# A change to a kernel

A Trainium2 kernel in raw Bass. Each change is traced through the code before it is run; then its result is given, and at the end why.

## The inputs

From the reference program:

~~~python
D_MODEL = 1024
BATCH = 1
SEQ = 256
DEPTH = 2
CTX_LEN = 256
GRID_W = 64
EPS = 1e-6
N_MOD = 9
D_FF = 2816
FNET_GROUPS = 4
FNET_GROUP_DIM = 128
FNET_DIM = FNET_GROUPS * FNET_GROUP_DIM
NA_HEADS = 8
NA_HEAD_DIM = 64
NA_DIM = NA_HEADS * NA_HEAD_DIM
NA_KH = 8
NA_KW = 16
AB_IN_DIM = FNET_DIM + 3 * NA_DIM
AB_OUT_DIM = FNET_DIM + NA_DIM
MLA_HEADS = 8
MLA_NOPE = 128
MLA_ROPE = 64
MLA_V = 128
MLA_Q_RANK = 384
MLA_KV_RANK = 128
MLA_IN_DIM = MLA_Q_RANK + MLA_KV_RANK + MLA_ROPE
ROPE_BASE = 10000.0
Q_BLOCK = 128
N_EVEN = (DEPTH + 1) // 2
N_ODD = DEPTH // 2
DEPTH_2 = 1
ATTN_GROUPS = ((128, 1), (512, 4), (2048, 16))
N_ATTN_GROUPS = 3
HEADS_PER_GROUP = 8
HEAD_DIM_A = 64
ATTN_GROUP_WIDTH = HEADS_PER_GROUP * HEAD_DIM_A
ATTN_QKV_WIDTH = N_ATTN_GROUPS * ATTN_GROUP_WIDTH
DN_HEADS = 8
DN_HEAD_DIM = 128
DN_WIDTH = DN_HEADS * DN_HEAD_DIM
CONV_WIDTH = 4
CHUNK = 64
N_EXPERT_GROUPS = 4
EXPERTS_PER_GROUP = 4
N_EXPERTS = N_EXPERT_GROUPS * EXPERTS_PER_GROUP
def setup_inputs(seed=0):
    out = dict(first_inputs(seed))
    for name, value in second_inputs(seed + 1).items():
        if name != "x":
            out[name + "_2"] = value
    return out
def setup_inputs(seed=0):
    import zlib
    import numpy as np
    out = dict(_drawn_inputs(seed))
    spreads = {}
    factors = {'norm_g': 3.672,
     'ab_rpb': 8.0,
     'mla_g_q': 8.0,
     'mla_g_kv': 8.0,
     'q_norm_2': 5.176,
     'k_norm_2': 8.0,
     'dn_out_norm_2': 2.88,
     'b_router_group_2': 5.364,
     'b_router_expert_2': 8.0,
     'norm_ple_2': 18.278}
    for name, (base, spread) in spreads.items():
        noise = np.random.default_rng([zlib.crc32(name.encode()), seed]).standard_normal(out[name].shape)
        drawn = base * np.exp(spread * noise) if base else spread * noise
        out[name] = __import__('jax').numpy.asarray(drawn.astype(out[name].dtype))
    for name, factor in factors.items():
        out[name] = (out[name] * factor).astype(out[name].dtype)
    return out
~~~

## The kernel

This version passes the check below. Parts that the changes do not touch are left out, as marked.

~~~python
from contextlib import ExitStack, contextmanager
import numpy as np
import concourse.bass as bass
from concourse import mybir
F32 = mybir.dt.float32
F32R = mybir.dt.float32r
ALU = mybir.AluOpType
ACT = mybir.ActivationFunctionType
AX = mybir.AxisListType
P = 128
D = 1024
KT = D // P
SEQ = 256
TOK = 2 * SEQ
QT = SEQ // P
# ... lines 16 to 20 left out
NEG = -1e30
# ... lines 22 to 46 left out
FIRST, COUNT, READS = {}, {}, {}
_u, _r = 0, (1, 1, 1, 1)
for _name, _n, _, _g in STREAM:
# ... lines 50 to 84 left out
def host_constants():
    i = np.arange(P)
    eye = np.eye(P)
    half = (i[:, None] // 64 == i[None, :] // 64).astype(float)
# ... lines 89 to 109 left out
    add = [np.where(o, 0.0, NEG) for o in ok]
# ... lines 111 to 113 left out
    up = np.where(i[None, :] >= i[:, None], 0.0, NEG)
# ... lines 115 to 129 left out
def chunk_maker(inputs):
# ... lines 131 to 139 left out
    def up(g, u):
        a = np.stack([fm(g), fm(u)], 1)
        return np.ascontiguousarray(a).reshape(-1, P, UNIT)
    def down(w):
        a = fm(w)
        n, _, kt, _ = a.shape
# ... lines 146 to 151 left out
    def pack(w, per):
        a = fm(w)
        n, _, kt, _ = a.shape
# ... lines 155 to 181 left out
def host_inputs(inputs):
    f = {k: np.asarray(v) for k, v in inputs.items()}
    cols = lambda v: v.reshape(-1, P).T
# ... lines 185 to 199 left out
    bias = np.where(inside, f["ab_rpb"][0][:, ri, ci], np.float32(NEG))
    bias = bias.reshape(8, QT, P, SEQ).transpose(2, 0, 1, 3)
    tall = lambda w: w.reshape(KT, P, -1).transpose(1, 0, 2).reshape(P, -1)
    w_small = np.concatenate([tall(f["w_in_2"][0][:, 8704:8720]), tall(np.concatenate(
# ... lines 204 to 206 left out
    out.update(params=np.concatenate([params[n] for n, _ in PARAMS], 1), x_t=x, bias=bias,
               ple=feat(f["p_2"][0, 0]), w_small=w_small)
    return {k: np.ascontiguousarray(v) for k, v in out.items()}
PHASES = ["ada", "ffn0", "mixer_a", "ffn1", "ffn2", "mla", "ffn3", "final", "attn_b", "delta", "merge", "moe", "ple"]
def build_program(nc, dram, out, last_phase="ple"):
    ctx = ExitStack()
    phases = PHASES[:PHASES.index(last_phase) + 1]
    with ctx:
        def sb(name, shape, dt=F32):
            return ctx.enter_context(nc.sbuf_tensor(name, shape, dt))
        def sem(name):
            return ctx.enter_context(nc.semaphore(name))
# ... lines 219 to 221 left out
        wlo = [sb(f"wlo{s}", [P, UNIT], F32R) for s in range(SLOTS)]
        H = KT * TOK
        A = FF_TILES * TOK
        h_at = nc.sbuf_base
        h_all = sb("h_all", [P, 2 * H], F32R)
        a_at = nc.sbuf_base
        a_all = sb("a_all", [P, 2 * A], F32R)
        assert h_at % 32 == 0 and a_at == h_at + 8 * H and nc.sbuf_base == a_at + 8 * A
        base = sb("base", [P, 3 * P])
        par = sb("par", [P, NPAR])
        gbuf = [sb(f"gbuf{j}", [P, TOK]) for j in range(2)]
        std = [sb(f"std{j}", [P, TOK]) for j in range(2)]
        sqb = gbuf
        small_hi, small_lo = sb("small_hi", [P, 288], F32R), sb("small_lo", [P, 288], F32R)
# ... lines 236 to 242 stand in the diff
        hwork = nc.alloc_sbuf_tensor_at("hwork", [P, 2 * H], F32, offset=h_at)
        def W(at, *shape):
            n = int(np.prod(shape))
            return view(work[:, at:at + n], shape)
        def R(at, *shape):
            n = int(np.prod(shape))
            return view(a_all[:, at:at + n], shape)
        def view(ap, shape):
            if len(shape) == 1:
                return ap
            if len(shape) == 2:
                return ap.rearrange("p (a b) -> p a b", a=shape[0])
            return ap.rearrange("p (a b c) -> p a b c", a=shape[0], b=shape[1])
        h_hi, h_lo = (view(h_all[:, j * H:(j + 1) * H], (KT, TOK)) for j in range(2))
# ... lines 257 to 263 left out
        lin = ctx.enter_context(nc.psum_tensor("lin", [P, 4, 512], F32))
# ... lines 265 to 268 left out
        units_done = sem("units_done")
        lin_read = [sem(f"lin_read{b}") for b in range(4)]
# ... lines 271 to 273 left out
        def S(name):
            if name not in made:
                made[name] = sem(name)
            return made[name]
        A_U, A_Q, A_K, A_V = (j * 2048 for j in range(4))
        A_DFT, A_BIAS, A_FV, A_P, A_PT, A_CAT = 8192, 9472, 13568, 14592, 15616, 16640
        M_CQ, M_CKV, M_KR, M_QR = 0, 768, 1280, 1792
        M_CQH, M_CQL, M_CKH, M_CKL = 2816, 3584, 4352, 4864
        M_KRR, M_QRR, M_QN, M_KN, M_V, M_P, M_PT, M_ROPE, M_O = (
            5376, 5888, 6912, 8960, 13056, 17152, 18176, 19200, 19840)
        B_QK, B_V, B_BANDS, B_P, B_PT, B_OA = 0, 6144, 9216, 10368, 11904, 13440
        OA_HI, OA_LO = 20480, 21504
        D_CV, D_Z, D_A, D_T, D_TT, D_Q1, D_AT, D_TMP = 0, 6144, 8192, 10240, 12288, 14336, 16384, 18432
        C_GATE, C_M, C_MH, C_ML, OB_HI, OB_LO = 10240, 14336, 16384, 18432, 0, 2048
        h_wide = view(hwork[:, 0:H], (KT, TOK))
        def delta_table(n):
            return h_wide[:, n // 2, SEQ + (n % 2) * P:SEQ + (n % 2 + 1) * P]
        def softmax_items(kind):
            items = []
            for h in range(8):
                half, t2 = slice(64 * (h % 2), 64 * (h % 2) + 64), h // 2
                for qt in range(QT):
                    q0 = qt * P
                    if kind == "window":
                        q, k, v = W(A_Q, 4, TOK), W(A_K, 4, TOK), W(A_V, 4, 512)
                        bias = W(A_BIAS, 8, QT * SEQ)[:, h, qt * SEQ:(qt + 1) * SEQ]
# ... lines 300 to 346 left out
        NORMS = {
            "ffn0": (0, TOK, "load"), "mixer_a": (1, TOK, "down0"), "ffn1": (2, TOK, "ab_out"),
            "ffn2": (3, TOK, "down1"), "mla": (4, TOK, "down2"), "ffn3": (5, SEQ, "mla_o"),
            "final": (6, SEQ, "down3"), "attn_b": (7, SEQ, "final"), "moe": (8, SEQ, "b_out"),
            "ple": (9, SEQ, "exp_down"),
        }
        def squares_of(phase):
            return W(4096, KT, TOK) if NORMS[phase][2] in ("ab_out", "mla_o", "b_out") else h_wide
        def norm_gain(phase, k, s):
            if phase in ("ffn0", "mixer_a", "ffn1", "ffn2", "mla", "ffn3"):
# ... lines 357 to 362 stand in the diff
            return 12 if stage.startswith("down") else 16 if stage == "exp_down" else 4
        def width(stage, j):
            return 6 * P if stage.startswith("down") and j % 3 == 2 else SIZES[stage]
        beta, alpha, minus_abs, soft, decay_rate, gate = (
            view(small[:, 32:48], (2, 8)), view(small[:, 48:64], (2, 8)), view(small[:, 64:80], (2, 8)),
            view(small[:, 80:96], (2, 8)), small[:, 96:104], view(small[:, 112:128], (2, 8)))
        cum, minus_cum, tail, grown, minus_grown = (
            view(small[:, 128:144], (2, 8)), view(small[:, 144:160], (2, 8)), small[:, 160:168],
            small[:, 168:176], small[:, 176:184])
        v_rows = view(hwork[:, H:2 * H], (KT, TOK))[:, :, SEQ:TOK]
# ... lines 373 to 379 left out
        def scalar_delta(act, group_norm):
            with act.Fori(0, 6) as i:
                for j in range(4):
                    act.wait_ge(lin_read[j], i + READS["b_conv"][j] + 1)
                    act.activation(wide(W(D_CV, 24, SEQ)[:, bass.ds(i * 4 + j, 1)]), gbuf[j % 2][:, 0:SEQ], ACT.Silu)\
                        .then_inc(S("conv_done"), 1)
            with act.Fori(0, 2) as i:
                for j in range(4):
                    act.wait_ge(units_done, i * 4 + FIRST["b_z"] + j + 1)
                    act.activation(wide(W(D_Z, 8, SEQ)[:, bass.ds(i * 4 + j, 1)]), lin[:, j, 0:SEQ], ACT.Silu)\
                        .then_inc(lin_read[j], 1)
# ... lines 391 to 410 left out
            for m in range(4 * LEVELS):
# ... lines 412 to 414 left out
                act.activation(W(D_Q1, 2, 512)[:, m % 2], lin[:, m % 2], ACT.Copy).then_inc(S("q1_read"), 1)
            act.wait_ge(S("delta_o_read"), 4)
            group_norm("delta_out")
        def vector_delta(dve, own, link, parts, begin, through, split, group_norm):
            def conv_turn(i, j):
# ... lines 420 to 425 left out
                dve.wait_ge(units_done, i * 4 + FIRST["b_conv"] + j + 1)
# ... lines 427 to 433 left out
                ins.then_inc(lin_read[j], 1)
# ... lines 435 to 441 left out
            dve.scalar_tensor_tensor(minus_abs, alpha, -1.0, alpha, ALU.mult, ALU.min).then_inc(S("alpha_ready"), 1)
# ... lines 443 to 450 left out
            dve.tensor_tensor(tail, pair[0][:, 1, 16:24], cum[:, 0], ALU.subtract).then_inc(S("cum_ready"), 1)
            dve.wait_ge(S("grown_ready"), 1)
            link(dve.scalar_tensor_tensor(minus_grown, grown, -1.0, beta[:, 1], ALU.mult, ALU.mult))
            for r in range(6):
                dve.wait_ge(S("turn_full"), r + 1)
                for c in range(4):
                    h, n = (2 * r + c // 2, c % 2) if r < 4 else (4 * (r - 4) + c, 0)
                    dst = v_rows[:, h, n * P:(n + 1) * P] if r < 4 else k_tail[:, h]
# ... lines 459 to 461 left out
            dve.wait_ge(S("delta_tables_in"), 16)
            four = lambda ap: ap.unsqueeze(1).broadcast_to([P, 4, P])
            for bt in range(4):
# ... lines 465 to 478 left out
                dve.tensor_tensor(q, q, view(gbuf[bt % 2][:, 0:SEQ], (2, P)), ALU.mult).then_inc(S("products_read"), 1)
# ... lines 480 to 482 left out
            for t in range(4 * LEVELS + 1):
                if t < 4 * LEVELS:
# ... lines 485 to 487 left out
                    dve.tensor_tensor(W(D_TMP + 512 * (t % 2), 4, P), lower[:, 4 * bt:4 * bt + 4],
                                      four(delta_table(3 + level)), ALU.mult).then_inc(S("level_ready"), 1)
# ... lines 490 to 536 left out
        def vector_moe(dve, own, link):
# ... lines 538 to 540 left out
            dve.wait_ge(S("desc_in"), 16)
# ... lines 542 to 553 left out
            dve.tensor_tensor(r_exp, gl, b4(gmax), ALU.subtract).then_inc(S("router_step"), 1)
# ... lines 555 to 565 left out
            dve.tensor_tensor(e2, m2, m1, ALU.subtract).then_inc(S("router_step"), 1)
# ... lines 567 to 580 left out
        def load_unit(sp, stage, i, j):
# ... lines 582 to 587 left out
            elif FIRST[stage] < SPLIT0 or (isinstance(i, int) and u < SPLIT0 + SLOTS):
                sp.wait_ge(units_done, u - SLOTS + 1)
# ... lines 590 to 612 left out
        PHASE_STAGES = {
            "ada": ["ada"], "ffn0": ["up0", "down0"], "mixer_a": ["ab_uqk", "ab_v", "ab_out"],
            "ffn1": ["up1", "down1"], "ffn2": ["up2", "down2"],
            "mla": ["mla_in", "mla_uq", "mla_uk", "mla_uv", "mla_o"], "ffn3": ["up3", "down3"], "final": [],
            "attn_b": ["b_qk", "b_v"], "delta": ["b_conv", "b_z", ], "merge": ["b_gates", "branch_a", "branch_b", "b_out"],
            "moe": ["exp_up", "exp_down"], "ple": ["ple_gate", "ple_w"],
        }
        @block.sync
        def _(sp):
            for name, dst in (("params", par[:, :]), ("c_base", base[:, :])):
                sp.dma_start(dst, dram[name]).then_inc(S("params_in"), 16)
            sp.dma_start(x[:, :, :], dram["x_t"]).then_inc(S("x_in"), 16)
            for ph in phases:
                for stage in PHASE_STAGES[ph]:
# ... lines 627 to 650 stand in the diff
            item = [0]
            group = [0]
            squares = [0]
            def done_here(ins):
                act.wait_ge(act_own, own.inc(ins))
            def norm(ph):
                n, cols, src = NORMS[ph]
                for k in range(KT):
                    if src == "load":
# ... lines 660 to 683 stand in the diff
                    act.wait_ge(units_done, i * 4 + FIRST[stage] + j + 1)
                    act.activation(place(i * 4 + j), lin[:, b, 0:cols], func, scale=scale).then_inc(lin_read[b], 1)
                n = COUNT[stage] // 4
                if n > 1:
                    with act.Fori(0, n) as i:
# ... lines 689 to 693 left out
            def ffn(stage, cols):
                with act.Fori(0, COUNT[stage] // 4) as i:
                    for j in range(2):
                        g = 2 * j
                        act.wait_ge(units_done, i * 4 + FIRST[stage] + g + 1)
                        act.wait_ge(inner_ready, i * 2 + INNER[stage] + j + 1)
                        act.activation(gbuf[j][:, 0:cols], lin[:, g, 0:cols], ACT.Silu).then_inc(lin_read[g], 1)
            def group_norm(kind):
                items = group_norms(kind)
                buf = {}
                def square(n):
                    for src in items[n][0]:
# ... lines 706 to 708 left out
                        act.activation(sqb[q % 2][:, 0:src.shape[1]], src, ACT.Square).then_inc(S("group_sq"), 1)
                        squares[0] += 1
                def root(n):
                    sources, _, inv, _ = items[n]
                    cols = sources[0].shape[1]
                    g = group[0]
                    act.wait_ge(S("group_summed"), buf[n])
# ... lines 716 to 722 stand in the diff
                for n in range(len(items) + 1):
                    if n < len(items):
                        square(n)
                        buf[n] = squares[0]
                    if n:
                        root(n - 1)
            def softmaxes(kind, p_at, pt_at, p_len):
                items = softmax_items(kind)
                N = len(items)
                for t in range(N + 1):
                    if t < N:
                        _, cols, scale, _, _, _ = items[t]
# ... lines 735 to 738 left out
                        act.activation(W(p_at, 2, p_len)[:, t % 2, 0:cols], pair[t % 2].rearrange("p a b -> p (a b)")[:, 0:cols],
                                       ACT.Exp, bias=small[:, 16 + n % 2:17 + n % 2], scale=scale,
                                       accum_out=small[:, 18 + n % 2:19 + n % 2]).then_inc(S("exp_ready"), 1)
# ... lines 742 to 751 left out
            act.activation(cond[:, :, :], view(P_("cond"), (KT, 2)), ACT.Silu).then_inc(S("cond_ready"), 1)
            row = W(0, 2, 512)
            with act.Fori(0, 18) as i:
                for j in range(2):
                    act.wait_ge(units_done, i * 8 + 4 * j + 4)
                    act.wait_ge(S("ada_turned"), i * 2 + j + 1)
                    act.activation(row[0:2, j, :], lin[0:2, j, :], ACT.Copy).then_inc(lin_read[j], 1)
            for ph in phases:
# ... lines 760 to 763 left out
                if ph == "mixer_a":
                    copy_out("ab_uqk", TOK, lambda j: W(A_U, 12, TOK)[:, bass.ds(j, 1)].rearrange("p a t -> p (a t)"))
                    for b in range(4):
                        act.wait_ge(units_done, FIRST["ab_v"] + 4)
                        act.activation(W(A_V, 4, 512)[:, b], lin[:, b], ACT.Copy).then_inc(lin_read[b], 1)
# ... lines 769 to 775 left out
                if ph == "mla":
                    for j in range(5):
                        act.wait_ge(units_done, FIRST["mla_in"] + j + 1)
                        cols = SEQ if j < 3 else TOK
                        dst = W(M_CQ, 3, SEQ)[:, j] if j < 3 else W(M_CKV if j == 3 else M_KR, TOK)
                        act.activation(dst, lin[:, j % 4, 0:cols], ACT.Copy).then_inc(lin_read[j % 4], 1)
                    act.wait_ge(lin_read[0], READS["mla_in end"][0])
                    act.wait_ge(lin_read[3], READS["mla_in end"][3])
                    group_norm("mla")
                    for n in range(12):
                        act.wait_ge(units_done, FIRST["mla_uq"] + n // 2 + 1)
                        dst = W(M_QN, 8, SEQ)[:, n] if n < 8 else W(M_QR, 4, SEQ)[:, n - 8]
                        act.activation(dst, lin[:, n % 4, 0:SEQ], ACT.Copy).then_inc(lin_read[n % 4], 1)
                    for n in range(8):
                        act.wait_ge(units_done, FIRST["mla_uk"] + n // 4 + 1)
                        act.activation(W(M_KN, 8, TOK)[:, n], lin[:, n % 4], ACT.Copy).then_inc(lin_read[n % 4], 1)
                    for n in range(8):
                        act.wait_ge(units_done, FIRST["mla_uv"] + n // 4 + 1)
                        act.activation(W(M_V, 4, 1024)[:, n % 4, (n // 4) * 512:(n // 4 + 1) * 512], lin[:, n % 4],
                                       ACT.Copy).then_inc(lin_read[n % 4], 1)
                    softmaxes("mla", M_P, M_PT, 512)
                if ph == "attn_b":
                    copy_out("b_qk", SEQ, lambda j: W(B_QK, 24, SEQ)[:, bass.ds(j, 1)].rearrange("p a t -> p (a t)"))
                    for nb in range(3):
                        for tt in range(2):
                            b = 2 * (nb % 2) + tt
                            act.wait_ge(units_done, FIRST["b_v"] + 4 * nb + 4)
                            act.activation(W(B_V, QT, 1536)[:, tt, nb * 512:(nb + 1) * 512], lin[:, b], ACT.Copy)\
                                .then_inc(lin_read[b], 1)
# ... lines 805 to 819 left out
            act.dma_start(out, x[:, :, 0:out.shape[2]]).then_inc(S("out_done"), 16)
            act.wait_ge(S("out_done"), 16)
        @block.vector
        def _(dve):
            own = Tally(vec)
            item, group = [0], [0]
            def link(ins):
                dve.wait_ge(vec, own.inc(ins))
            def split(stage, i, j):
# ... lines 829 to 833 left out
                dve.wait_ge(units_done, u - SLOTS + 1)
# ... lines 835 to 862 left out
            def parts(hi, lo, src, sem_):
                link(dve.tensor_copy(hi, src))
                dve.tensor_tensor(lo, src, hi.bitcast(F32), ALU.subtract).then_inc(sem_, 1)
            def norm(ph):
# ... lines 867 to 892 stand in the diff
                experts = stage == "exp_up"
                dve.wait_ge(units_done, i * 4 + FIRST[stage] + j + 1)
                dve.wait_ge(lin_read[j - 1], i + READS[stage][j - 1] + 1)
                g = gbuf[p][:, 0:cols]
                if experts:
                    row = combine_rows[:, bass.ds(i, 1), :].rearrange("p a t -> p (a t)") if not isinstance(i, int) \
                        else combine_rows[:, i]
                    link(dve.tensor_tensor(g, g, row, ALU.mult))
                dve.tensor_tensor(g, g, lin[:, j, 0:cols], ALU.mult).then_inc(lin_read[j], 1)
                dve.wait_ge(lin_read[j], i + READS[stage][j] + 1)
                hi, lo = (e_hi, e_lo) if experts else (a_hi, a_lo)
                at = lambda v: (v[:, t, 0:cols] if isinstance(t, int)
                                else v[:, bass.ds(t, 1), 0:cols].rearrange("p a t -> p (a t)"))
                link(dve.tensor_copy(at(hi), g))
                dve.tensor_tensor(at(lo), g, at(hi).bitcast(F32), ALU.subtract).then_inc(inner_ready, 1)
# ... lines 908 to 914 left out
            def add_to_x(stage, j_unit, d, b, nth, scale_of, cols):
                dve.wait_ge(units_done, j_unit + 1)
# ... lines 917 to 923 left out
                ins.then_inc(lin_read[b], 1)
# ... lines 925 to 955 left out
            def softmaxes(kind, p_at, p_len):
                items = softmax_items(kind)
                N = len(items)
                for t in range(N + 2):
                    if t < N:
                        _, cols, scale, _, _, _ = items[t]
# ... lines 962 to 965 left out
                        m = small[:, 16 + n % 2:17 + n % 2]
                        link(dve.tensor_reduce(m, pair[t % 2].rearrange("p a b -> p (a b)")[:, 0:cols], AX.X, ALU.max))
                        dve.tensor_scalar(m, m, -scale, None, ALU.mult).then_inc(S("max_ready"), 1)
                    if 1 <= t <= N:
                        n, cols = item[0] + t - 1, items[t - 1][1]
                        dve.wait_ge(S("exp_ready"), n + 1)
                        r = small[:, 20 + n % 2:21 + n % 2]
                        link(dve.reciprocal(r, small[:, 18 + n % 2:19 + n % 2]))
                        p = W(p_at, 2, p_len)[:, (t - 1) % 2, 0:cols]
                        dve.tensor_scalar(p, p, r, None, ALU.mult).then_inc(S("probs_ready"), 1)
                    if t >= 2:
                        n, (_, _, _, _, dst, rows) = item[0] + t - 2, items[t - 2]
                        dve.wait_ge(S("o_full"), n + 1)
# ... lines 979 to 984 stand in the diff
            dve.sem_inc(inner_ready, 2)
            dve.sem_inc(S("mods_copied"), 2)
            flat = mods.rearrange("p a b -> p (a b)")
            with dve.Fori(0, 18) as i:
# ... lines 989 to 993 left out
            link(dve.tensor_tensor(mods[:, :, :], mods[:, :, :], P_("ada_b").unsqueeze(2).broadcast_to([P, 144, 2]), ALU.add))
            for layer in range(2):
                for n, m in enumerate((1, 4, 7)):
                    r = layer * 72 + m * 8
                    g = P_("norm_g")[:, (layer * 3 + n) * 8:(layer * 3 + n) * 8 + 8].unsqueeze(2).broadcast_to([P, 8, 2])
# ... lines 999 to 1002 left out
            for ph in phases:
                if ph.startswith("ffn"):
                    n = ph[3]
                    layer, m, cols = int(n) // 2, (2, 8)[int(n) % 2], TOK if ph != "ffn3" else SEQ
# ... lines 1007 to 1011 left out
                if ph == "mixer_a":
# ... lines 1013 to 1018 left out
                    for b in range(4):
                        dve.wait_ge(lin_read[b], READS["ab_v end"][b])
                    dve.tensor_scalar(W(A_Q, 2048), W(A_Q, 2048), NA_SCALE, None, ALU.mult).then_inc(S("na_q_ready"), 1)
# ... lines 1022 to 1032 left out
                if ph == "mla":
# ... lines 1034 to 1045 left out
                    dve.wait_ge(S("rope_in"), 16)
                    rope = W(M_ROPE, 640)
                    cos, sin = rope[:, P:P + SEQ], rope[:, P + SEQ:P + 2 * SEQ]
                    for b in range(4):
                        dve.wait_ge(lin_read[b], READS["mla_uq end"][b])
                    link(dve.tensor_copy(W(M_KRR, TOK)[:, SEQ:TOK], W(M_KR, TOK)[:, SEQ:TOK]))
                    for n in range(5):
                        src = W(M_QR, 4, SEQ)[:, n] if n < 4 else W(M_KR, TOK)[:, 0:SEQ]
                        dst = W(M_QRR, 4, SEQ)[:, n] if n < 4 else W(M_KRR, TOK)[:, 0:SEQ]
                        dve.wait_ge(S("rotated"), n + 1)
                        link(dve.tensor_tensor(dst, pair[0][:, n % 2, 0:SEQ], sin, ALU.mult))
                        dve.tensor_tensor(src, src, cos, ALU.mult).then_inc(S("rotated_read"), 1)
                        dve.wait_ge(S("rotated_read"), n + 1)
                        dve.tensor_tensor(dst, dst, src, ALU.add).then_inc(S("rope_done"), 1)
# ... lines 1060 to 1066 left out
                if ph == "attn_b":
                    begin("b_qk")
                    norm(ph)
                    dve.wait_ge(S("w_small_in"), 16)
# ... lines 1071 to 1080 left out
                if ph == "merge":
# ... lines 1082 to 1084 left out
                    for b in range(4):
                        dve.wait_ge(lin_read[b], READS["b_gates end"][b])
                    for n in range(8):
# ... lines 1088 to 1091 left out
                        dve.wait_ge(units_done, FIRST["branch_a"] + n // 2 + 1)
                        dve.tensor_tensor(W(C_M, 8, SEQ)[:, n], lin[:, n % 4, 0:SEQ], W(C_GATE, 16, SEQ)[:, n], ALU.mult)\
                            .then_inc(lin_read[n % 4], 1)
                    for n in range(8):
                        if n + LOOK < 8:
                            split("branch_b", (n + LOOK) // 4, (n + LOOK) % 4)
                        dve.wait_ge(units_done, FIRST["branch_b"] + n + 1)
                        t = W(C_GATE, 16, SEQ)[:, 8 + n]
                        dve.tensor_tensor(t, lin[:, n % 4, 0:SEQ], t, ALU.mult).then_inc(lin_read[n % 4], 1)
                        dve.wait_ge(lin_read[n % 4], READS["branch_b"][n % 4] + n // 4 + 1)
                        m = W(C_M, 8, SEQ)[:, n]
                        link(dve.tensor_tensor(m, m, t, ALU.add))
                    begin("b_out")
                    parts(R(C_MH, 2048), R(C_ML, 2048), W(C_M, 2048), S("merged_ready"))
                    out_stage("b_out", SEQ)
                if ph == "moe":
                    begin("exp_up")
                    norm(ph)
                    vector_moe(dve, own, link)
                    ffn_up("exp_up", SEQ)
                    begin("exp_down")
                    down("exp_down", SEQ)
                if ph == "ple":
# ... lines 1115 to 1120 stand in the diff
                            split("ple_gate", (j + LOOK) // 4, (j + LOOK) % 4)
                    begin("ple_w")
                    for b in range(4):
                        dve.wait_ge(lin_read[b], READS["ple_gate end"][b])
                    for n in range(8):
                        dve.wait_ge(units_done, FIRST["ple_w"] + n // 4 + 1)
                        t = W(8192, 8, SEQ)[:, n]
                        dve.tensor_tensor(t, lin[:, n % 4, 0:SEQ], t, ALU.mult).then_inc(lin_read[n % 4], 1)
                        dve.wait_ge(lin_read[n % 4], READS["ple_w"][n % 4] + n // 4 + 1)
                        link(dve.tensor_tensor(x[:, n, 0:SEQ], x[:, n, 0:SEQ], t, ALU.add))
            link(dve.tensor_copy(small[:, 22:23], eps[:, :]))
            dve.sem_inc(S("x_final"), 1)
        @block.tensor
        def _(pe):
            item, group, squares = [0], [0], [0]
            def ready(stage, i, j):
                pe.wait_ge(weights_split, i * body(stage) + (FIRST[stage] + j - SPLIT0 + 1))
# ... lines 1138 to 1145 stand in the diff
                    ins = pe.matmul(out_, b, hi[n], start=False, stop=stop and n == len(cols) - 1)
                return ins
            def streamed(out_, slot, c0, c1, hi, lo, start, stop):
                a, b = whi[slot][:, c0:c1], wlo[slot][:, c0:c1]
                pe.matmul(out_, hi, a, start=start, stop=False)
                pe.matmul(out_, hi, b, start=False, stop=False)
                return pe.matmul(out_, lo, a, start=False, stop=stop)
            def norm(ph):
                n, cols, _ = NORMS[ph]
                for k in range(KT):
# ... lines 1156 to 1166 stand in the diff
                        for j in range(4):
                            one(i, j)
                else:
                    for i in range(n):
                        for j in range(4):
                            one(i, j)
                return n, rest
# ... lines 1174 to 1181 stand in the diff
                with pe.Fori(0, 2) as i:
                    for d in range(4):
                        bank_free(down_, d, i)
                        for j in range(per):
                            slot = ready(down_, i, d * per + j)
                            ks = list(range(8 * j, min(total, 8 * j + 8)))
                            if d == 0:
# ... lines 1189 to 1195 stand in the diff
                    g = group[0]
                    cols = sources[0].shape[1]
                    if g >= 2:
                        pe.wait_ge(S("group_std"), g - 1)
# ... lines 1200 to 1206 left out
            def softmaxes(kind, p_at, pt_at, p_len):
                items = softmax_items(kind)
                N = len(items)
                for t in range(N + 2):
                    if t < N:
                        ops, cols, _, _, _, _ = items[t]
# ... lines 1213 to 1257 left out
            with pe.Fori(0, 18) as i:
                for j in range(2):
                    bank_free("ada", j, i)
                    for q in range(4):
                        u = 4 * j + q
                        pe.wait_ge(raw_loaded[q], (i * 2 + j + 1) * 16)
                        for kk in range(2):
                            ins = pe.matmul(lin[0:2, j, :], cond[:, 2 * q + kk, :], raw[q][:, kk * 512:(kk + 1) * 512],
                                            start=q + kk == 0, stop=q + kk == 4)
                        ins.then_inc(units_done, 1)
                for j in range(2):
                    pe.wait_ge(lin_read[j], i + READS["ada"][j] + 1)
# ... lines 1270 to 1274 left out
            for ph in phases:
                if ph in NORMS:
                    norm(ph)
                if ph.startswith("ffn"):
# ... lines 1279 to 1286 stand in the diff
                            if j == 0:
                                bank_free("ab_v", tt, 0)
                            for kk in range(2):
                                k = 2 * j + kk
                                t = slice(tt * P, (tt + 1) * P)
                                ins = streamed(lin[:, tt], slot, kk * 512, kk * 512 + 512, h_hi[:, k, t], h_lo[:, k, t],
                                               k == 0, k == KT - 1)
                        ins.then_inc(units_done, 1)
                    for b in range(4):
                        pe.wait_ge(lin_read[b], READS["ab_v end"][b])
                    pe.wait_ge(S("dft_in"), 16)
                    dft = W(A_DFT, 1280)
# ... lines 1299 to 1320 left out
                    pe.wait_ge(S("bias_in"), 16)
                    pe.wait_ge(S("na_q_ready"), 1)
                    pe.wait_ge(S("dft_outer_read"), 8)
                    softmaxes("window", A_P, A_PT, 512)
                    softmaxes("context", A_P, A_PT, 512)
# ... lines 1326 to 1337 stand in the diff
                    cq = [[R(at, 3, SEQ)[:, k] for k in range(3)] for at in (M_CQH, M_CQL)]
                    for j in range(6):
                        slot = ready("mla_uq", 0, j)
                        for half in range(2):
                            n = 2 * j + half
                            bank_free("mla_uq", n % 4, n // 4)
                            ins = stationary(lin[:, n % 4, 0:SEQ], slot, range(3 * half, 3 * half + 3), cq[0], cq[1], True, True)
                        ins.then_inc(units_done, 1)
                    ck = [R(at, TOK) for at in (M_CKH, M_CKL)]
                    for n in range(8):
                        if n % 4 == 0:
                            slot = ready("mla_uk", 0, n // 4)
                        bank_free("mla_uk", n % 4, n // 4)
                        ins = stationary(lin[:, n % 4], slot, [n % 4], [ck[0]], [ck[1]], True, True)
                        if n % 4 == 3:
                            ins.then_inc(units_done, 1)
                    for n in range(8):
                        if n % 4 == 0:
                            slot = ready("mla_uv", 0, n // 4)
                        bank_free("mla_uv", n % 4, n // 4)
                        t = slice((n % 4) * P, (n % 4 + 1) * P)
                        ins = streamed(lin[:, n % 4], slot, 0, 512, ck[0][:, t], ck[1][:, t], True, True)
                        if n % 4 == 3:
                            ins.then_inc(units_done, 1)
                    pe.wait_ge(S("rope_in"), 16)
                    for b in range(4):
                        pe.wait_ge(lin_read[b], READS["mla_uv end"][b])
                    for n in range(5):
# ... lines 1366 to 1368 left out
                        pe.matmul(pair[0][:, n % 2, 0:SEQ], W(M_ROPE, 640)[:, 0:P], src, start=True, stop=True)\
                            .then_inc(S("rotated"), 1)
                    pe.wait_ge(S("rope_done"), 5)
                    softmaxes("mla", M_P, M_PT, 512)
# ... lines 1373 to 1380 stand in the diff
                            for tt in range(QT):
                                b = 2 * (nb % 2) + tt
                                if j == 0:
                                    bank_free("b_v", b, nb // 2)
                                for kk in range(2):
                                    k = 2 * j + kk
                                    t = slice(tt * P, (tt + 1) * P)
                                    ins = streamed(lin[:, b], slot, kk * 512, kk * 512 + 512, h_hi[:, k, t], h_lo[:, k, t],
                                                   k == 0, k == KT - 1)
                            ins.then_inc(units_done, 1)
                    group_norm("qk")
                    pe.wait_ge(S("group_done"), 14)
                    pe.wait_ge(S("bands_in"), 16)
                    for b in range(4):
                        pe.wait_ge(lin_read[b], READS["b_v end"][b])
                    softmaxes("banded", B_P, B_PT, 768)
                if ph == "delta":
# ... lines 1398 to 1404 left out
                    pe.wait_ge(S("delta_tables_in"), 16)
# ... lines 1406 to 1481 left out
                if ph == "merge":
                    panels("b_gates", tiles(h_hi, SEQ), tiles(h_lo, SEQ))
                    for n in range(8):
                        if n % 2 == 0:
                            slot = ready("branch_a", 0, n // 2)
                        bank_free("branch_a", n % 4, n // 4)
                        oa = [[R(at, 4, SEQ)[:, k] for k in range(4)] for at in (OA_HI, OA_LO)]
                        ins = stationary(lin[:, n % 4, 0:SEQ], slot, range(4 * (n % 2), 4 * (n % 2) + 4), oa[0], oa[1], True, True)
                        if n % 2:
                            ins.then_inc(units_done, 1)
                    pe.wait_ge(S("ob_ready"), 1)
                    panels("branch_b", tiles(R(OB_HI, 8, SEQ), SEQ), tiles(R(OB_LO, 8, SEQ), SEQ))
# ... lines 1494 to 1500 stand in the diff
                        if j >= 2:
                            pe.wait_ge(S("comb_read"), j - 1)
                        for e in (2 * j, 2 * j + 1):
                            for tt in range(QT):
                                at = (e % 2) * SEQ + tt * P
                                ins = pe.matmul(pair[1][:, j % 2, at:at + P], combine[:, tt, e:e + 1].to_broadcast([P, P]), ident,
                                                start=True, stop=True)
# ... lines 1508 to 1515 stand in the diff
                        if n % 4 == 0:
                            slot = ready("ple_w", 0, n // 4)
                        bank_free("ple_w", n % 4, n // 4)
                        ins = stationary(lin[:, n % 4, 0:SEQ], slot, range(2 * (n % 4), 2 * (n % 4) + 2), pl[0], pl[1], True, True)
                        if n % 4 == 3:
                            ins.then_inc(units_done, 1)
    return nc
def kernel(**inputs):
# ... lines 1524 to 1527 left out
    dram = {n: nc.dram_tensor(n, a.shape, mybir.dt.from_np(a.dtype), kind="ExternalInput").ap() for n, a in arrays.items()}
    out = nc.dram_tensor("out", (P, KT, SEQ), F32, kind="ExternalOutput").ap()
# ... lines 1530 to 1533 left out
~~~

## The check

Each version is built for the chip and then run in the instruction-level simulator with its race detector on. The run must end, and the outputs must be finite and agree with the reference within bounds. A version can fail by a data race, a semaphore race, a deadlock, NaN or inf, wrong values, a read of memory that it has not written, or a refusal by the build. The simulator fills memory that was never written with NaN and refuses most reads of bytes that still belong to an earlier tile.

## Change 1, to the kernel above

~~~diff
--- before.py
+++ after.py
@@ -236,7 +236,7 @@
         mods = sb("mods", [P, 2 * N_MOD * KT, 2])
         gains = sb("gains", [P, 6, KT, 2])
         cond = sb("cond", [P, KT, 2])
-        eps = sb("eps", [P, 1])
+        eps, zero = sb("eps", [P, 1]), sb("zero", [P, 1])
         small = sb("small", [P, 512])
         ident, ones, half_ones = base[:, 0:P], base[:, P:2 * P], base[:, 2 * P:3 * P]
         work = nc.alloc_sbuf_tensor_at("work", [P, 2 * A], F32, offset=a_at)
@@ -357,6 +357,8 @@
                 return gains[:, NORMS[phase][0], k, s:s + 1]
             name = {"final": "final_g", "attn_b": "norm_mix", "moe": "norm_ffn", "ple": "norm_ple"}[phase]
             return P_(name)[:, k:k + 1]
+        def norm_shift(n, k, s):
+            return mod(n // 3, (0, 3, 6)[n % 3], k, s) if n < 6 else zero[:, :]
         def mod(layer, m, k, s):
             return mods[:, layer * 72 + m * 8 + k, s:s + 1]
         def body(stage):
@@ -627,24 +629,36 @@
                     load_stage(sp, stage)
         @block.gpsimd
         def _(pool):
-            if "mixer_a" in phases:
-                pool.wait_ge(lin_read[3], READS["down0 end"][3])
-                pool.dma_start(W(A_DFT, 1280), dram["c_dft"]).then_inc(S("dft_in"), 16)
-                pool.dma_start(W(A_BIAS, 4096), dram["bias"].rearrange("p a b c -> p (a b c)")).then_inc(S("bias_in"), 16)
-            if "mla" in phases:
-                pool.wait_ge(lin_read[3], READS["down2 end"][3])
-                pool.dma_start(W(M_ROPE, 640), dram["c_rope"]).then_inc(S("rope_in"), 16)
-            if "attn_b" in phases:
-                pool.wait_ge(lin_read[3], READS["down3 end"][3])
-                pool.dma_start(W(B_BANDS, 1152), dram["c_bands"]).then_inc(S("bands_in"), 16)
-                pool.dma_start(W(OA_HI, 288), dram["w_small"]).then_inc(S("w_small_in"), 16)
-                pool.wait_ge(S("h_ready"), 2 * 7 + 1)
-                pool.dma_start(h_wide[:, 0:5, SEQ:TOK], dram["c_delta"].rearrange("p (a b) -> p a b", a=5))\
-                    .then_inc(S("delta_tables_in"), 16)
-                pool.dma_start(small[:, 0:4], dram["c_desc"]).then_inc(S("desc_in"), 16)
-            if "ple" in phases:
-                pool.wait_ge(lin_read[3], READS["exp_down end"][3])
-                pool.dma_start(W(20480, QT, SEQ), dram["ple"]).then_inc(S("ple_in"), 16)
+            def norm_low(ph):
+                n, cols, _ = NORMS[ph]
+                for k in range(KT):
+                    pool.wait_ge(S("h_hi_ready"), 8 * n + k + 1 - (8 if n > 6 else 0))
+                    for s in range(cols // SEQ):
+                        t = slice(s * SEQ, (s + 1) * SEQ)
+                        ins = pool.scalar_tensor_tensor(h_lo[:, k, t], W(0, KT, TOK)[:, k, t], norm_shift(n, k, s),
+                                                        h_hi[:, k, t].bitcast(F32), ALU.add, ALU.subtract)
+                    ins.then_inc(S("h_ready"), 1)
+            for ph in phases:
+                if ph == "mixer_a":
+                    pool.wait_ge(lin_read[3], READS["down0 end"][3])
+                    pool.dma_start(W(A_DFT, 1280), dram["c_dft"]).then_inc(S("dft_in"), 16)
+                    pool.dma_start(W(A_BIAS, 4096), dram["bias"].rearrange("p a b c -> p (a b c)")).then_inc(S("bias_in"), 16)
+                if ph == "mla":
+                    pool.wait_ge(lin_read[3], READS["down2 end"][3])
+                    pool.dma_start(W(M_ROPE, 640), dram["c_rope"]).then_inc(S("rope_in"), 16)
+                if ph == "attn_b":
+                    pool.wait_ge(lin_read[3], READS["down3 end"][3])
+                    pool.dma_start(W(B_BANDS, 1152), dram["c_bands"]).then_inc(S("bands_in"), 16)
+                    pool.dma_start(W(OA_HI, 288), dram["w_small"]).then_inc(S("w_small_in"), 16)
+                    pool.dma_start(small[:, 0:4], dram["c_desc"]).then_inc(S("desc_in"), 16)
+                if ph == "ple":
+                    pool.wait_ge(lin_read[3], READS["exp_down end"][3])
+                    pool.dma_start(W(20480, QT, SEQ), dram["ple"]).then_inc(S("ple_in"), 16)
+                if ph in NORMS and ph != "final":
+                    norm_low(ph)
+                if ph == "attn_b":
+                    pool.dma_start(h_wide[:, 0:5, SEQ:TOK], dram["c_delta"].rearrange("p (a b) -> p a b", a=5))\
+                        .then_inc(S("delta_tables_in"), 16)
         @block.scalar
         def _(act):
             own = Tally(act_own)
@@ -660,24 +674,20 @@
                         if k == 0:
                             act.wait_ge(S("x_in"), 16)
                     elif src == "final":
-                        if k % 4 == 0:
-                            act.wait_ge(S("h_ready"), 2 * 6 + k // 4 + 1)
+                        act.wait_ge(S("h_ready"), 8 * 6 + k + 1)
                     else:
                         act.wait_ge(lin_read[k % 4], READS[src][k % 4] + k // 4 + 1)
                     act.activation(squares_of(ph)[:, k, 0:cols], x[:, k, 0:cols], ACT.Square).then_inc(S("sq_ready"), 1)
                 act.wait_ge(S("sums_done"), n + 1)
                 act.activation(std[0][:, 0:cols], norm_bank[:, 0:cols], ACT.Sqrt, scale=1 / D, bias=eps[:, :])\
                     .then_inc(S("std_ready"), 1)
-                if n < 6:
-                    layer, m = n // 3, (0, 3, 6)[n % 3]
-                    for k in range(KT):
-                        if k % 4 == 0:
-                            act.wait_ge(S("h_scaled"), 2 * n + k // 4 + 1)
-                        for s in range(cols // SEQ):
-                            v = W(0, KT, TOK)[:, k, s * SEQ:(s + 1) * SEQ]
-                            ins = act.activation(v, v, ACT.Identity, bias=mod(layer, m, k, s))
-                        if k % 4 == 3:
-                            ins.then_inc(S("h_shifted"), 1)
+                for k in range(KT if ph != "final" else 0):
+                    act.wait_ge(S("h_scaled"), 8 * n + k + 1 - (8 if n > 6 else 0))
+                    for s in range(cols // SEQ):
+                        t = slice(s * SEQ, (s + 1) * SEQ)
+                        ins = act.activation(h_hi[:, k, t], W(0, KT, TOK)[:, k, t], ACT.Identity,
+                                             bias=norm_shift(n, k, s))
+                    ins.then_inc(S("h_hi_ready"), 1)
             def copy_out(stage, cols, place, func=ACT.Copy, scale=1.0, wait=None):
                 def one(i, j):
                     b = j % 4
@@ -716,7 +726,7 @@
                     if g >= 2:
                         act.wait_ge(S("group_done"), g - 1)
                     else:
-                        act.wait_ge(S("h_ready"), 2 * NORMS["mla"][0] + 2)
+                        act.wait_ge(S("h_ready"), 8 * NORMS["mla"][0] + 8)
                     act.activation(std[g % 2][:, 0:cols], pair[1][:, g % 2, 0:cols], ACT.Sqrt, scale=inv, bias=eps[:, :])\
                         .then_inc(S("group_std"), 1)
                     group[0] += 1
@@ -867,26 +877,13 @@
                 n, cols, _ = NORMS[ph]
                 dve.wait_ge(S("std_ready"), n + 1)
                 link(dve.reciprocal(std[1][:, 0:cols], std[0][:, 0:cols]))
-                for half in range(2):
-                    for k in range(4 * half, 4 * half + 4):
-                        for s in range(cols // SEQ):
-                            t = slice(s * SEQ, (s + 1) * SEQ)
-                            dst = x[:, k, t] if ph == "final" else W(0, KT, TOK)[:, k, t]
-                            ins = dve.scalar_tensor_tensor(dst, x[:, k, t], norm_gain(ph, k, s), std[1][:, t],
-                                                           ALU.mult, ALU.mult)
-                    if ph == "final":
-                        ins.then_inc(S("h_ready"), 1)
-                    elif n < 6:
-                        ins.then_inc(S("h_scaled"), 1)
-                    else:
-                        link(ins)
-                if ph == "final":
-                    return
-                for half in range(2):
-                    k = slice(4 * half, 4 * half + 4)
-                    if n < 6:
-                        dve.wait_ge(S("h_shifted"), 2 * n + half + 1)
-                    parts(h_hi[:, k, 0:cols], h_lo[:, k, 0:cols], W(0, KT, TOK)[:, k, 0:cols], S("h_ready"))
+                for k in range(KT):
+                    for s in range(cols // SEQ):
+                        t = slice(s * SEQ, (s + 1) * SEQ)
+                        dst = x[:, k, t] if ph == "final" else W(0, KT, TOK)[:, k, t]
+                        ins = dve.scalar_tensor_tensor(dst, x[:, k, t], norm_gain(ph, k, s), std[1][:, t],
+                                                       ALU.mult, ALU.mult)
+                    ins.then_inc(S("h_ready" if ph == "final" else "h_scaled"), 1)
             def inner(stage, cols, i, j):
                 p = j // 2
                 t = i * 2 + p
@@ -979,6 +976,7 @@
                         dve.tensor_copy(dst, lin[rows, 2 + (t - 2) % 2, 0:P]).then_inc(S("o_read"), 1)
                 item[0] += N
                 dve.wait_ge(S("o_read"), item[0])
+            dve.memset(zero[:, :], 0.0)
             link(dve.memset(eps[:, :], EPS))
             for b in range(4):
                 dve.sem_inc(lin_read[b], 1)
@@ -1115,6 +1113,7 @@
                     begin("ple_gate")
                     norm(ph)
                     dve.wait_ge(S("ple_in"), 16)
+                    dve.wait_ge(S("h_ready"), 8 * NORMS[ph][0] + 8)
                     parts(R(0, 512), R(512, 512), W(20480, 512), S("ple_split"))
                     for j in range(8):
                         if j + LOOK < 8:
@@ -1138,8 +1137,10 @@
                 return (FIRST[stage] + j) % SLOTS
             def bank_free(stage, b, nth):
                 pe.wait_ge(lin_read[b], nth + READS[stage][b])
-            def stationary(out_, slot, cols, hi, lo, start, stop):
+            def stationary(out_, slot, cols, hi, lo, start, stop, norm_of=None):
                 for n, c in enumerate(cols):
+                    if norm_of:
+                        pe.wait_ge(S("h_ready"), 8 * NORMS[norm_of][0] + n + 1)
                     a, b = whi[slot][:, c * P:(c + 1) * P], wlo[slot][:, c * P:(c + 1) * P]
                     pe.matmul(out_, a, hi[n], start=start and n == 0, stop=False)
                     pe.matmul(out_, a, lo[n], start=False, stop=False)
@@ -1156,11 +1157,12 @@
                     pe.wait_ge(S("sq_ready"), n * KT + k + 1)
                     ins = pe.matmul(norm_bank[:, 0:cols], ones, squares_of(ph)[:, k, 0:cols], start=k == 0, stop=k == KT - 1)
                 ins.then_inc(S("sums_done"), 1)
-            def panels(stage, hi, lo):
+            def panels(stage, hi, lo, norm_of=None):
                 def one(i, j):
                     slot = ready(stage, i, j)
                     bank_free(stage, j % 4, i)
-                    stationary(lin[:, j % 4, 0:hi[0].shape[1]], slot, range(KT), hi, lo, True, True).then_inc(units_done, 1)
+                    stationary(lin[:, j % 4, 0:hi[0].shape[1]], slot, range(KT), hi, lo, True, True,
+                               norm_of if j == 0 else None).then_inc(units_done, 1)
                 n, rest = divmod(COUNT[stage], 4)
                 if n > 1:
                     with pe.Fori(0, n) as i:
@@ -1174,8 +1176,7 @@
             def tiles(v, cols):
                 return [v[:, k, 0:cols] for k in range(KT)]
             def ffn(up, down_, cols):
-                pe.wait_ge(S("h_ready"), H_READY[up])
-                panels(up, tiles(h_hi, cols), tiles(h_lo, cols))
+                panels(up, tiles(h_hi, cols), tiles(h_lo, cols), NORM_OF[up])
                 hi, lo = (e_hi, e_lo) if up == "exp_up" else (a_hi, a_lo)
                 total = EXP_TILES if up == "exp_up" else FF_TILES
                 per = COUNT[down_] // KT
@@ -1189,7 +1190,7 @@
                                 pe.wait_ge(inner_ready, INNER[up] + ks[-1] + 1 + 2)
                             stationary(lin[:, d, 0:cols], slot, range(len(ks)), [hi[:, k, 0:cols] for k in ks],
                                        [lo[:, k, 0:cols] for k in ks], j == 0, j == per - 1).then_inc(units_done, 1)
-            H_READY = {"up0": 2, "up1": 6, "up2": 8, "up3": 12, "exp_up": 18}
+            NORM_OF = {"up0": "ffn0", "up1": "ffn1", "up2": "ffn2", "up3": "ffn3", "exp_up": "moe"}
             def group_norm(kind):
                 items = group_norms(kind)
                 for sources, mat, _, _ in items:
@@ -1279,8 +1280,7 @@
                     n = ph[3]
                     ffn("up" + n, "down" + n, SEQ if n == "3" else TOK)
                 if ph == "mixer_a":
-                    pe.wait_ge(S("h_ready"), 4)
-                    panels("ab_uqk", tiles(h_hi, TOK), tiles(h_lo, TOK))
+                    panels("ab_uqk", tiles(h_hi, TOK), tiles(h_lo, TOK), ph)
                     for j in range(4):
                         slot = ready("ab_v", 0, j)
                         for tt in range(4):
@@ -1326,12 +1326,12 @@
                     pe.wait_ge(S("cat_ready"), 2)
                     panels("ab_out", tiles(h_hi, TOK), tiles(h_lo, TOK))
                 if ph == "mla":
-                    pe.wait_ge(S("h_ready"), 10)
                     for j in range(5):
                         cols = SEQ if j < 3 else TOK
                         slot = ready("mla_in", 0, j)
                         bank_free("mla_in", j % 4, j // 4)
-                        stationary(lin[:, j % 4, 0:cols], slot, range(KT), tiles(h_hi, cols), tiles(h_lo, cols), True, True)\
+                        stationary(lin[:, j % 4, 0:cols], slot, range(KT), tiles(h_hi, cols), tiles(h_lo, cols), True, True,
+                                   ph if j == 0 else None)\
                             .then_inc(units_done, 1)
                     group_norm("mla")
                     pe.wait_ge(S("latents_ready"), 2)
@@ -1373,8 +1373,7 @@
                     pe.wait_ge(S("cat_ready"), 4)
                     panels("mla_o", tiles(h_hi, SEQ), tiles(h_lo, SEQ))
                 if ph == "attn_b":
-                    pe.wait_ge(S("h_ready"), 16)
-                    panels("b_qk", tiles(h_hi, SEQ), tiles(h_lo, SEQ))
+                    panels("b_qk", tiles(h_hi, SEQ), tiles(h_lo, SEQ), ph)
                     for nb in range(3):
                         for j in range(4):
                             slot = ready("b_v", 0, 4 * nb + j)
@@ -1494,7 +1493,7 @@
                     pe.wait_ge(S("merged_ready"), 1)
                     panels("b_out", tiles(R(C_MH, 8, SEQ), SEQ), tiles(R(C_ML, 8, SEQ), SEQ))
                 if ph == "moe":
-                    pe.wait_ge(S("h_ready"), 18)
+                    pe.wait_ge(S("h_ready"), 8 * NORMS[ph][0] + 8)
                     small_product(pair[0][:, 0], 8 * 16, 20, S("logits_full"))
                     pe.wait_ge(S("combine_ready"), 1)
                     for j in range(8):
@@ -1508,8 +1507,7 @@
                         ins.then_inc(S("comb_full"), 1)
                     ffn("exp_up", "exp_down", SEQ)
                 if ph == "ple":
-                    pe.wait_ge(S("h_ready"), 20)
-                    panels("ple_gate", tiles(h_hi, SEQ), tiles(h_lo, SEQ))
+                    panels("ple_gate", tiles(h_hi, SEQ), tiles(h_lo, SEQ), ph)
                     pe.wait_ge(S("ple_split"), 1)
                     pl = [[R(at, 2, SEQ)[:, k] for k in range(2)] for at in (0, 512)]
                     for n in range(8):
~~~

### Trace

1. The hunks in order.
 - `zero` [P,1] joins `eps`, and `norm_shift` returns a `mods` column for n < 6, else `zero`.
 - Pool gains `norm_low`, which waits `h_hi_ready`, writes `h_lo` and increments `h_ready`. Its DMAs move into the phase loop, and `c_delta` and `c_desc` change place.
 - ACT writes `h_hi` per k and waits `h_scaled`. The `final` source and the group norm get new `h_ready` counts.
 - DVE norm only scales, with one increment per k. `h_shifted`, `parts` and their links go. `zero` is memset.
 - DVE in `ple` gains a wait on `h_ready`.
 - PE: `stationary` and `panels` take `norm_of` and wait per k. `H_READY` goes, moe's wait is rescaled, and the mla, attn_b and ple waits become per-k ones.

2. Does the new tile shift an alias? `h_at` and `a_at` are taken before `zero` is allocated, and `work` and `hwork` use those saved offsets. The asserts are evaluated earlier as well. Growth is a few bytes.

3. Counts. `h_scaled` and `h_hi_ready` get 8 per norm except `final`.
 - n=0: ACT waits 1..8. n=3: 25..32. n=5: 41..48.
 - n=7: 8*7+k+1-8 = 49..56. n=9: 65..72, against totals of 9*8 = 72. Pool uses the same formula.
 - `h_ready` also gets 8 in `final` from DVE: 48 after ffn3, 56 after final, 64 after attn_b, 72 after moe, 80 after ple.
 - PE waits 57..64 for attn_b, 72 for moe's small product, 73..80 for ple. ACT squares for attn_b wait 49..56, matching DVE's final increments. The mla group norm waits 40 = 8*4+8.

4. Two engines increment `h_ready`; can one's increment meet the other's wait? Pool reaches 48 in ffn3. PE's first up3 unit waits through 48, and only then can `units_done`, the down3 reads and `std_ready` for n=6 follow, so DVE's 49th comes after. Pool's 57th needs `h_hi_ready` 49, which needs ACT after `h_scaled` 49, which DVE issues after its final increments; moreover `std_ready` for attn_b needs all eight of them through ACT's squares. The order is fixed on both sides.

5. Only the last `s` instruction of each k signals. For TOK columns, s=0 and s=1 run on one engine. ACT and DVE are strict FIFO in the Trainium skill's PSUM page. On Pool each core finishes its share of s=0 before its share of s=1, and the increment fires once all eight cores have joined. Pool touches disjoint columns in the two instructions and reads nothing that another Pool instruction has just written. No stale Pool read arises.

6. Operands of `pool.scalar_tensor_tensor`: output `h_lo`, inputs `W(0, ...)`, `h_hi` as F32, and a [P,1] scalar, all in SBUF and all starting at partition 0. GpSimd's PSUM ban is not met. ACT writes the F32R `h_hi` from fp32 `W` with Identity and a [P,1] bias; like the former `tensor_copy` into F32R, the output dtype does the rounding. The value of lo is (v + shift) - hi, the same residual as before, so the split sum is preserved. For n > 6 shift is 0.

7. Who writes `zero` and `mods` first? DVE memsets `zero` before the linked `eps` memset, and the ada work precedes any norm. The first reads on ACT and Pool follow `h_scaled`, a later DVE increment. Closed for both names.

8. Does anything overwrite `W(0..4095)` while Pool still reads it? `a_hi` shares that memory, and `inner` writes there for t=0. It begins with `dve.wait_ge(units_done, i * 4 + FIRST[stage] + j + 1)`. Unit 0 of the up stage runs k=0..7 and waits 8n+1..8n+8 before completing, so Pool's instruction with the eighth increment is complete. In mixer_a the first `copy_out` into `W(A_U...)` waits the first unit, in mla the copy to `W(M_CQ...)` does, in attn_b the copy into `W(B_QK...)` does. In ple `parts(R(0, 512), ...)` would come before any unit; the added wait of 80 closes it.

9. moe: `vector_moe` follows the norm with lines left out. Its printed steps work on router values, and PE's logits need `h_ready` 72. Where the early operands sit is not printed; nothing visible writes `W(0...)` before the logits.

10. `h_hi` holds squares for some norms (`h_wide`). ACT overwrites it only after `sums_done` n+1, which PE's last norm matmul signals, so all eight squares were consumed. For ab_out, mla_o and b_out squares sit in `W(4096...)`, clear of the scaled tile ending at 4096. Earlier PE reads of `h_hi` and `h_lo` precede those sum matmuls, and TensorE matmuls complete in order by the skill's tensor page. Pool's `h_lo` writes come behind `h_hi_ready`, hence behind the same point.

11. Next norm's squares into `h_wide` against Pool's reads of `h_hi`: the squares wait on a down stage or later, behind PE's `h_ready` waits. Closed.

12. DMAs. `c_delta` goes to `h_wide[:, 0:5, SEQ:TOK]`. It used to wait 15; now Pool has passed `h_hi_ready` 56. The attn_b norm touches only columns 0:SEQ. The last users of SEQ:TOK in the mla norm and projections lie behind down3. `c_desc` to `small[:, 0:4]` now waits only down3 end; printed uses of `small` start at column 16. The rope, bands and dft targets start at 8192 or above, outside the scaled tile.

13. Deadlock? Pool in `ple` waits exp_down end and then `h_hi_ready`, whose norm depends on exp_down too. `mla` waits down2 end in the same way. At the mixer_a entry Pool has finished ffn0's eight increments, which PE needs before down0. In its per-k waits PE waits `h_ready` after `ready` and `bank_free`. Weight splitting is begun before `norm` in the printed phases, and ACT and Pool do not depend on that PE unit for the norm. The loop's repeated constant waits with j == 0 stay satisfied.

14. `std[1]` is read by DVE's scalings. ACT's group roots overwrite std only after 40, which follows `h_scaled` 40. The removed `link` calls guarded DVE reading its own `W(0)`; DVE no longer reads it. In attn_b DVE rereads the `x` it wrote in final, and `std_ready` 8 covers all eight writes. Closed.

15. Weighing: the riskiest new access is Pool's late read of `W(0...)` against DVE's `a_hi` and `R(0, 512)` writes, closed by PE's eight per-k waits and `dve.wait_ge(S("h_ready"), 8 * NORMS[ph][0] + 8)`. The residual doubt is in the hidden router lines and in Pool accepting the instruction. No fault is found, so a pass is expected.

Verdict before the run: it passes the check (chance of passing: 83 in 100).

### Result

The version was refused by the build.

~~~text
ValueError: I-1592: Engine Pool is invalid for TensorScalarPtr instruction. Must be DVE. A scalar_tensor_tensor runs only on the Vector engine (DVE), and the compiler refuses the program. Use nc.vector.scalar_tensor_tensor
  line 1528, in kernel: build_program(nc, dram, out)
  line 630, in build_program: @block.gpsimd
  line 658, in _: norm_low(ph)
  line 638, in norm_low: ins = pool.scalar_tensor_tensor(h_lo[:, k, t], W(0, KT, TOK)[:, k, t], norm_shift(n, k, s),
~~~

## Trying a fix

The build stops at I-1592: Pool may not run `scalar_tensor_tensor`, which belongs to the Vector engine only. The traceback leads through `norm_low(ph)` to the change's new `ins = pool.scalar_tensor_tensor(h_lo[:, k, t], ...)`. That call folds two operations into one: adding `norm_shift(n, k, s)` and subtracting `h_hi`. Pool needs a two-tensor operation, so the shifted value must already lie in `W(0, KT, TOK)`. ACT can store it there, as it did before the change for n < 6, then round it into `h_hi` and signal `h_hi_ready`. The rounding reads what ACT has just written, so `done_here` must stand between. Shifting on Pool would need two Pool instructions and a wait or an explicit drain between them; calling DVE would undo the move. No other printed Pool compute call exists.

~~~diff
--- before.py
+++ after.py
@@ -636,6 +636,6 @@
                     for s in range(cols // SEQ):
                         t = slice(s * SEQ, (s + 1) * SEQ)
-                        ins = pool.scalar_tensor_tensor(h_lo[:, k, t], W(0, KT, TOK)[:, k, t], norm_shift(n, k, s),
-                                                        h_hi[:, k, t].bitcast(F32), ALU.add, ALU.subtract)
+                        ins = pool.tensor_tensor(h_lo[:, k, t], W(0, KT, TOK)[:, k, t],
+                                                 h_hi[:, k, t].bitcast(F32), ALU.subtract)
                     ins.then_inc(S("h_ready"), 1)
             for ph in phases:
@@ -686,6 +686,8 @@
                     for s in range(cols // SEQ):
                         t = slice(s * SEQ, (s + 1) * SEQ)
-                        ins = act.activation(h_hi[:, k, t], W(0, KT, TOK)[:, k, t], ACT.Identity,
-                                             bias=norm_shift(n, k, s))
+                        v = W(0, KT, TOK)[:, k, t]
+                        if n < 6:
+                            done_here(act.activation(v, v, ACT.Identity, bias=norm_shift(n, k, s)))
+                        ins = act.activation(h_hi[:, k, t], v, ACT.Identity, bias=zero[:, :])
                     ins.then_inc(S("h_hi_ready"), 1)
             def copy_out(stage, cols, place, func=ACT.Copy, scale=1.0, wait=None):
~~~

Pool now runs only `tensor_tensor`, an elementwise operation the engine has. `h_hi_ready` follows both the shifted `W` and `h_hi`, and its counts stay. `done_here` orders the ACT read after the write, and the shift happens once for n < 6 and never for n > 6. New risks are the extra `act_own` increments, whose `Tally` is not printed, and Pool's F32R output. The refusal also hid every runtime fault, such as a race around the reused `W`, so a pass is likely but not certain. Chance of passing: 74 in 100.

The patched version passed the check.

The run confirms that Pool accepts `tensor_tensor` into `h_lo`, and that the shift, rounding and counts pass the check; the patched version was not run on a chip. The patch cures the fault and keeps the residual on Pool. It gives up the fused shift: for n < 6 ACT runs one more activation and one more wait per slice. The necessity of `done_here` was not tested alone.

## Why change 1 failed

The deciding rule comes from the build's message: a `scalar_tensor_tensor` belongs to the Vector engine alone, wherever its operands lie. The Trainium skill's GPSIMD page describes `TENSOR_TENSOR` on Pool, the form that the patched version uses. Before the change `parts` formed the residual on DVE with `dve.tensor_copy` and `dve.tensor_tensor`, and Pool's printed body held only waits and DMAs.

The trace in hindsight. Step 6 went wrong. It took the operands of `pool.scalar_tensor_tensor` and checked only "all in SBUF and all starting at partition 0" and that "GpSimd's PSUM ban is not met". It checked memory and partitions and assumed that the engine accepts the opcode. Step 15 then named "Pool accepting the instruction" as a residual doubt, yet still forecast a pass.

The print gave a warning. Before the change, the printed `@block.gpsimd` body held only waits and `dma_start` calls, and every printed `scalar_tensor_tensor` stood on `dve`. The new line was therefore the first Pool compute instruction in the printed code. That alone proves nothing, but it made the opcode and engine pair the first thing to settle.

The counts in steps 3 and 4 hold on recounting. The refused build ran nothing, but the patched version kept those counts and Pool's per-k increments, so its pass also bears out the orderings argued in steps 5, 8 and 11. No second fault showed.

To carry over. When a change moves a compute instruction to another engine, check that this engine supports that exact instruction, `scalar_tensor_tensor` on Pool here, before tracing operands, counts or orderings.
